# A change to a kernel

A Trainium2 kernel in raw Bass. Each change is traced through the code before it is run; then its result is given, and at the end why.

## The inputs

From the reference program:

~~~python
D_MODEL = 1024
BATCH = 1
SEQ = 128
DEPTH = 2
DEC_BATCH = 1
DEC_SEQ = 128
PAST_LEN = 128
GRID_W = 64
N_HEADS = 4
QK_NOPE = 128
QK_ROPE = 64
V_DIM = 128
Q_LORA = 384
KV_LORA = 256
POOL_W = 512
POOL_GROUPS = 4
POOL_WINDOWS = (2, 4, 8, 16)
POOL_CH = POOL_W // POOL_GROUPS
D_MIX = N_HEADS * V_DIM + POOL_W
D_IN = Q_LORA + KV_LORA + QK_ROPE + POOL_W
D_FF = 2816
N_EXPERTS = 8
TOP_K = 2
D_FF_EXPERT = 3584
N_DENSE = (DEPTH + 1) // 2
N_MOE = DEPTH // 2
ROPE_BASE = 10000.0
EPS = 1e-6
Q_BLOCK = 128
kernel_name = "hymba_mla_pool_prefix_dit_step"
_drawn_inputs = setup_inputs
def setup_inputs(seed: int = 0) -> dict:
    key = jax.random.key(seed)
    ks = iter(jax.random.split(key, 32))
    f32 = jnp.float32
    def nrm(shape, fan_in, mult=1.0):
        return jax.random.normal(next(ks), shape, f32) * (mult * fan_in ** -0.5)
    def gain(shape):
        return 1.0 + 0.02 * jax.random.normal(next(ks), shape, f32)
    return {
        "x_prompt": jax.random.normal(next(ks), (BATCH, SEQ, D_MODEL), f32),
        "x_sample": jax.random.normal(next(ks), (DEC_BATCH, DEC_SEQ, D_MODEL), f32),
        "c": jax.random.normal(next(ks), (DEC_BATCH, D_MODEL), f32),
        "cache_ckv": jax.random.normal(next(ks), (DEC_BATCH, DEPTH, PAST_LEN, KV_LORA), f32),
        "cache_kpe": jax.random.normal(next(ks), (DEC_BATCH, DEPTH, PAST_LEN, QK_ROPE), f32),
        "c_ctx": jax.random.normal(next(ks), (D_MODEL,), f32),
        "norm1_g": gain((DEPTH, D_MODEL)),
        "norm2_g": gain((DEPTH, D_MODEL)),
        "w_ada": nrm((DEPTH, D_MODEL, 6 * D_MODEL), D_MODEL, 0.5),
        "b_ada": 0.02 * jax.random.normal(next(ks), (DEPTH, 6 * D_MODEL), f32),
        "w_in": nrm((DEPTH, D_MODEL, D_IN), D_MODEL),
        "q_norm_g": gain((DEPTH, Q_LORA)),
        "kv_norm_g": gain((DEPTH, KV_LORA)),
        "w_uq": nrm((DEPTH, Q_LORA, N_HEADS * (QK_NOPE + QK_ROPE)), Q_LORA),
        "w_ukv": nrm((DEPTH, KV_LORA, N_HEADS * (QK_NOPE + V_DIM)), KV_LORA),
        "w_pool": nrm((DEPTH, POOL_GROUPS, POOL_CH, POOL_CH), POOL_CH),
        "pool_scale": gain((DEPTH, POOL_W)),
        "w_out": nrm((DEPTH, D_MIX, D_MODEL), D_MIX),
        "ffn_w_gate": nrm((N_DENSE, D_MODEL, D_FF), D_MODEL),
        "ffn_w_up": nrm((N_DENSE, D_MODEL, D_FF), D_MODEL),
        "ffn_w_down": nrm((N_DENSE, D_FF, D_MODEL), D_FF),
        "moe_w_router": nrm((N_MOE, D_MODEL, N_EXPERTS), D_MODEL),
        "moe_w_gate": nrm((N_MOE, N_EXPERTS, D_MODEL, D_FF_EXPERT), D_MODEL),
        "moe_w_up": nrm((N_MOE, N_EXPERTS, D_MODEL, D_FF_EXPERT), D_MODEL),
        "moe_w_down": nrm((N_MOE, N_EXPERTS, D_FF_EXPERT, D_MODEL), D_FF_EXPERT),
        "final_norm_g": gain((D_MODEL,)),
    }
def setup_inputs(seed=0):
    import zlib
    import numpy as np
    out = dict(_drawn_inputs(seed))
    spreads = {}
    factors = {'cache_kpe': 3.466,
     'norm1_g': 2.874,
     'norm2_g': 3.145,
     'q_norm_g': 7.433,
     'kv_norm_g': 2.89,
     'pool_scale': 5.742,
     'final_norm_g': 2.796}
    for name, (base, spread) in spreads.items():
        noise = np.random.default_rng([zlib.crc32(name.encode()), seed]).standard_normal(out[name].shape)
        drawn = base * np.exp(spread * noise) if base else spread * noise
        out[name] = __import__('jax').numpy.asarray(drawn.astype(out[name].dtype))
    for name, factor in factors.items():
        out[name] = (out[name] * factor).astype(out[name].dtype)
    return out
~~~

## The kernel

This version passes the check below. Parts that the changes do not touch are left out, as marked.

~~~python
import numpy as np
import concourse.bass as bass
from concourse import mybir
from contextlib import ExitStack
D = 1024
T = 128
DEPTH = 2
PAST = 128
GRID_W = 64
NH = 4
NOPE = 128
ROPE = 64
# ... lines 13 to 23 left out
KD = D // 128
KQ = QL // 128
KK = KL // 128
N2 = 2 * T
# ... lines 28 to 50 left out
C_ID, C_ROT, C_COS, C_SIN, C_TRI, C_IOTA, C_CNT = (128 * i for i in range(7))
# ... lines 52 to 55 left out
def constants():
# ... lines 57 to 66 left out
    half = ROPE // 2
    freqs = (ROPE_BASE ** (-np.arange(0, half, 2, dtype=np.float32) / half)).astype(np.float32)
# ... lines 69 to 75 left out
    for g, w in enumerate(POOL_WINDOWS):
        cnt = np.minimum(t + w // 2, T) - np.maximum(t - w // 2, 0)
        out[:, C_CNT + g * 128:C_CNT + (g + 1) * 128] = (1.0 / cnt).astype(np.float32)
# ... lines 79 to 84 stand in the diff
    ("latents", 0): ((4, 5, 6), (6, 7), (0, 0)),
    ("softmax", 0): ((7, 8), (0, 1), (4, 5)),
# ... lines 87 to 96 left out
assert sorted(ADA_PLACE) == list(range(DEPTH * ADA_ITEMS))
def blocks_at(*place):
    return ADA_PLACES[place][0] if place in ADA_PLACES else ()
def before_in_bank(m, what):
    def bank(x):
        return ADA_PLACES[ADA_PLACE[x]][what][x % 2]
    return max((x for x in range(m) if bank(x) == bank(m)), default=None)
def stream():
# ... lines 105 to 107 left out
    for l in range(DEPTH):
# ... lines 109 to 124 left out
STREAM = stream()
# ... lines 126 to 130 left out
def first(kind, l, j):
    return PIECE0[ITEM[kind, l, j]]
# ... lines 133 to 169 left out
    earlier = [x for x in range(i) if E_SLOT[x] == E_SLOT[i]]
# ... lines 171 to 175 left out
def program(nc, ins, consts, y_prompt, y_sample, new_ckv, new_kpe):
# ... lines 177 to 183 left out
    SCALE = float(NOPE + ROPE) ** -0.5
    ctx = ExitStack()
    with ctx:
# ... lines 187 to 200 left out
        xT = sb("xT", 128, KD, N2)
# ... lines 202 to 205 left out
        mod = sb("mod", 128, DEPTH, 48, 2)
        amod = sb("amod", 128, DEPTH, 2, KD, 2)
        mrow = sb("mrow", 128, 2, ADA_COLS)
        rt = sb("rt", 128, 2)
# ... lines 210 to 220 left out
        hT = sq
# ... lines 222 to 229 left out
        hx = sb("hx", 128, KD, 2, N2, dt=f32r)
# ... lines 231 to 277 left out
        ps = ctx.enter_context(nc.psum_tensor("ps", [128, 8, 512], f32))
        in_slot = [sem(f"in_slot{i}") for i in range(ESLOTS)]
        high_ready, low_ready, pieces_used, direct_used = (sem(x) for x in ("high_ready", "low_ready", "pieces_used", "direct_used"))
# ... lines 281 to 288 left out
        normed, h_ready, h_last_ready = sem("normed"), sem("h_ready"), sem("h_last_ready")
        hxh_ready, hx_ready = sem("hxh_ready"), sem("hx_ready")
# ... lines 291 to 308 left out
        ident = cst[:, C_ID:C_ID + 128]
# ... lines 310 to 318 left out
        def shape_of(kind, j):
            if kind == "in":
                return KD, IN_COLS[j][1] - IN_COLS[j][0]
            return {"ada": (KD // 2, ADA_COLS), "out": (KD, 256), "gate": (KD, FC), "up": (KD, FC), "down": (FC // 128, D)}[kind]
        def raw_piece(n, half):
            kind, _, j = STREAM[n]
            k, width = shape_of(kind, j)
            a = slot(n, k, width)
            if kind in ("ada", "down"):
                return a[:, half * k // 2:(half + 1) * k // 2, :]
            if kind == "in" and j == 2 and half:
                return a[:, :, 128:].rearrange("p k (o n) -> p k o n", o=1).to_broadcast([128, KD, 2, ROPE])
            return a[:, :, half * 128:(half + 1) * 128]
# ... lines 332 to 338 left out
        def free(eng, n):
            kind, l, j = STREAM[n]
            if kind == "ada":
                eng.wait_ge(ada_used, 2 * ADA_ITEMS * l + j + 1)
            elif kind in DIRECT:
                eng.wait_ge(direct_used, 4 * l + DIRECT_USED[kind, j])
            else:
                eng.wait_ge(low_ready, PIECE0[n + 1])
        def mod_rows_of(m):
            return ps[:, ADA_PLACES[ADA_PLACE[m]][1][m % 2], :]
        def mod_turned(m):
            return ps[:, ADA_PLACES[ADA_PLACE[m]][2][m % 2], :].rearrange("p (q i x) -> p q i x", q=4, i=4)
        TURNED_BANKS = (3, 4, 5, 6)
        block = ctx.enter_context(nc.Block())
        @block.sync
        def _(sp):
            def by_rows(name):
                return ins[name].rearrange("l (k p) n -> l p k n", p=128)
# ... lines 357 to 368 left out
            for n, (kind, l, j) in enumerate(STREAM):
# ... lines 370 to 372 left out
                if kind == "cache":
# ... lines 374 to 376 left out
                elif kind == "pool":
                    sp.dma_start(slot(n, NG, 128), ins["w_pool"][l].rearrange("g c d -> c g d")).then_inc(s, 16)
                elif kind == "uq":
                    a, b = ((0, 2), (2, KQ))[j]
                    sp.dma_start(slot(n, b - a, NH * (NOPE + ROPE)), w["uq"][l][:, a:b, :]).then_inc(s, 16)
                elif kind == "ukv":
                    sp.dma_start(slot(n, KK, NH * (NOPE + VD)), w["ukv"][l]).then_inc(s, 16)
                elif kind == "ada":
                    b, half = divmod(j, 2)
                    sp.dma_start(slot(n, KD // 2, ADA_COLS), w["ada"][l][:, half * (KD // 2):(half + 1) * (KD // 2), b * ADA_COLS:(b + 1) * ADA_COLS]).then_inc(s, 16)
                elif kind == "down":
                    k = FC // 128
                    sp.dma_start(slot(n, k, D), w["down"][l // 2][:, j * k:(j + 1) * k, :]).then_inc(s, 16)
                else:
                    a, b = IN_COLS[j] if kind == "in" else (j * 256, (j + 1) * 256)
                    sp.dma_start(slot(n, KD, b - a), w[kind][l if kind in ("in", "out") else l // 2][:, :, a:b]).then_inc(s, 16)
            def load(e, i):
# ... lines 394 to 401 left out
                else:
                    k = 512 // width
                    for half, w in enumerate((e_gate, e_up)):
                        src = w[one, :, j * k:(j + 1) * k, E_COL[s]:E_COL[s] + 2 * width].rearrange("o p k n -> (o p) k n")
                        sp.dma_start(to[:, half * SLOT // 2:(half + 1) * SLOT // 2].rearrange("p (k n) -> p k n", k=k), src).then_inc(arrives, 16)
            def rest(e, rnd):
                joined = E_ITEM["d", 0, 0]
                for i in range(E_FIRST, E_ITEMS):
                    if i == joined - 1 and i >= E_FIRST:
                        sp.wait_ge(pieces_used, (e + NE * rnd) * E_ITEMS + (MP0 + max(before_in_slot(i), before_in_slot(joined))))
                    elif i != joined or i == E_FIRST:
                        sp.wait_ge(pieces_used, (e + NE * rnd) * E_ITEMS + (MP0 + before_in_slot(i)))
                    load(e, i)
            def first_of_next(e, k):
                for i in range(E_FIRST):
                    sp.wait_ge(pieces_used, k * E_ITEMS + (MP0 + E_ITEMS + before_in_slot(i)))
# ... lines 418 to 423 left out
            for i in range(E_FIRST):
# ... lines 425 to 429 left out
                else:
                    sp.wait_ge(pieces_used, MP0)
# ... lines 432 to 445 left out
            sp.wait_ge(stored, 16 * (2 + 2 * DEPTH))
        @block.gpsimd
        def _(pool):
            step = Steps(pool, pool_step)
            nc.gpsimd.memset(silu_c[:, :, :], 0.0).then_inc(silu_zero, 1)
            nc.gpsimd.memset(ones[:, :], 1.0).then_inc(ones_set, 1)
            pool.wait_ge(xT_done, 1)
# ... lines 453 to 459 stand in the diff
                    dst = (wa, wb)[g % 2]
                    n = TP - w + 1
                    for gg in range(g, NG):
                        last = nc.gpsimd.tensor_tensor(dst[:, gg, :, 0:n], src[:, gg, :, 0:n], src[:, gg, :, w // 2:w // 2 + n], ALU.add)
                    step(last)
                    cnt = cst[:, C_CNT + g * 128:C_CNT + (g + 1) * 128]
                    for b in range(2):
                        last = nc.gpsimd.tensor_tensor(poolT[:, g, b * T:(b + 1) * T], dst[:, g, b, PAD - w // 2:PAD - w // 2 + T], cnt, ALU.mult)
                    step(last)
                    for b in range(2):
                        last = nc.gpsimd.tensor_tensor(poolT[:, g, b * T:(b + 1) * T], poolT[:, g, b * T:(b + 1) * T], up[:, g, b, PAD:PAD + T], ALU.subtract)
                    if g == NG - 1:
                        last.then_inc(pool_ready, 1)
# ... lines 473 to 478 stand in the diff
            nc.gpsimd.memset(hm[:, 1, :], 0.0)
            nc.gpsimd.memset(acc[:, :, :], 0.0).then_inc(moe_zero, 1)
        @block.scalar
        def _(act):
# ... lines 483 to 488 left out
            def upto(q_end):
                for q in range(split[0], min(q_end, MP0)):
                    n = next(n for n in range(N0) if PIECE0[n + 1] > q)
                    half = q - PIECE0[n]
                    if half == 0:
                        act.wait_ge(in_slot[n % SLOTS], ARRIVED[n])
                    if q >= PIECES:
                        act.wait_ge(pieces_used, q - PIECES + 1)
                    raw = raw_piece(n, half)
                    A(next(halves(q, raw)), raw, ACT.Copy).then_inc(high_ready, 1)
# ... lines 499 to 504 left out
            def squares(t, pairs):
                for r in pairs:
                    act.wait_ge(x_ready, 4 * t + r + 1)
                    A(sq[:, 2 * r:2 * r + 2, :], xT[:, 2 * r:2 * r + 2, :], ACT.Square).then_inc(sq_ready, 1)
                    squared[0] += 1
            def norm_a(t):
                squares(t, range(squared[0] - 4 * t, 4))
                act.wait_ge(ms_ready, t + 1)
# ... lines 513 to 528 stand in the diff
                    act.wait_ge(modT_done, m - 1)
                A(mrow[:, m % 2, :], mod_rows_of(m), ACT.Copy).then_inc(mrow_ready, 1)
            for m in blocks_at("start", 0):
# ... lines 532 to 536 left out
            def mixer(l):
                if l:
                    upto(min(first("in", l, 0) + AHEAD, within("down", 0, FSTEPS - 1)))
# ... lines 540 to 543 left out
                norm_b(2 * l)
# ... lines 545 to 548 left out
                act.wait_ge(pieces_used, end("in", l, 2))
                A(cqT[:, 0:2, :], ps[:, 1, :], ACT.Copy)
                A(cqT[:, 2, :], ps[:, 2, 0:N2], ACT.Copy)
                A(kpe_raw, ps[:, 2, N2:2 * N2], ACT.Copy)
                step(A(rqk, ps[:, 3, :], ACT.Copy))
# ... lines 554 to 561 left out
                A(qT[:, 0:2, :], ps[:, 4, :], ACT.Copy)
                A(qT[:, 2:4, :], ps[:, 5, :], ACT.Copy)
                A(qpe, ps[:, 3, :], ACT.Copy).then_inc(qraw_ready, 1)
# ... lines 565 to 571 left out
                for h in range(NH):
                    for b, (a, z) in enumerate(((0, T), (T, 3 * T))):
                        last = A(p[:, h, a:z], ps[:, 4 + h, a:z], ACT.Exp, bias=stat[:, 8 + 2 * h + b:9 + 2 * h + b],
                                 scale=SCALE, accum_out=stat[:, 16 + 2 * h + b:17 + 2 * h + b])
# ... lines 576 to 580 left out
                A(pT[:, 1, :], ps[:, 2, 0:3 * 128], ACT.Copy).then_inc(pT_low_ready, 1)
# ... lines 582 to 587 left out
                A(hx[:, 2:4, 0, :], ps[:, 5, :].rearrange("p (h t) -> p h t", h=2), ACT.Copy).then_inc(oh_ready, 1)
# ... lines 589 to 591 left out
                A(kv_out[:, :], ps[:, 3, 0:KL + ROPE], ACT.Copy).then_inc(kv_out_ready, 1)
# ... lines 593 to 610 left out
            for c in range(FSTEPS):
# ... lines 612 to 614 left out
                act.wait_ge(pieces_used, end("gate", 0, c))
# ... lines 616 to 622 left out
                if c >= 2:
                    act.wait_ge(pieces_used, end("down", 0, c - 2))
                A(fx[:, c % 2, :, 0, :], fh[:, c % 2, :].rearrange("p (k t) -> p k t", t=N2), ACT.Copy).then_inc(fxh_ready, 1)
# ... lines 626 to 634 left out
            A(h2[:, 1, 512:1024], ps[:, 3, :], ACT.Copy).then_inc(h2_ready, 1)
            def take_xg(n):
                act.wait_ge(gat_done, n)
                A(xg[:, 0:4, :], ps[:, GATHER_BANK, 0:4 * CAP].rearrange("p (k t) -> p k t", k=4), ACT.Copy).then_inc(xg_first_ready, 1)
            def take_Y():
                A(Y[0:CAP, 0:512], ps[0:CAP, 3, :], ACT.Copy)
                A(Y[0:64, 512:1024], ps[0:64, 4, :], ACT.Copy).then_inc(Y_even_ready, 1)
            def experts(rnd):
# ... lines 643 to 648 left out
                def expert(e):
                    k = e + NE * rnd
                    act.wait_ge(pieces_used, k * E_ITEMS + MP0)
                    take_Y()
                    for s, width in enumerate(E_WIDTH):
                        act.wait_ge(pieces_used, k * E_ITEMS + (MP0 + GATE_UP_END[s]))
# ... lines 655 to 658 left out
                        A(hT_first[:, 0:n, :], ps[:, TURN_BANK, 0:width].rearrange("p (n t) -> p n t", n=n), ACT.Copy).then_inc(ehT_first_ready, 1)
# ... lines 660 to 662 left out
                act.wait_ge(pieces_used, NE * (rnd + 1) * E_ITEMS + MP0)
# ... lines 664 to 670 left out
            norm_a(2 * DEPTH)
            act.wait_ge(outT_done, 1)
            for b in range(2):
                A(yout[:, b * D:b * D + 512], ps[:, 1 + 2 * b, :], ACT.Copy).then_inc(y_first_ready, 1)
        @block.vector
        def _(dve):
# ... lines 677 to 680 left out
            def upto(q_end):
                for q in range(split[0], min(q_end, MP0)):
                    n = next(n for n in range(N0) if PIECE0[n + 1] > q)
                    raw = raw_piece(n, q - PIECE0[n])
                    hi, lo = halves(q, raw)
                    dve.wait_ge(high_ready, q + 1)
                    V.tensor_tensor(lo, raw, hi, ALU.subtract).then_inc(low_ready, 1)
# ... lines 688 to 691 left out
            for q in range(2):
                for b in range(2):
                    last = V.tensor_copy(xT[:, 4 * q:4 * q + 4, b * T:(b + 1) * T], ps[:, 1 + 2 * b + q, :].rearrange("p (k t) -> p k t", k=4))
            last.then_inc(x_ready, 4)
            dve.wait_ge(vecT_ready, 1)
            def norm_a(t, blocks=()):
                dve.wait_ge(ss_done, t + 1)
                V.tensor_scalar(rt[:, :], ps[:, 0, 0:2], 1.0 / D, EPS, ALU.mult, ALU.add).then_inc(ms_ready, 1)
                dve.wait_ge(rt_ready, t + 1)
                V.reciprocal(rt[:, :], rt[:, :]).then_inc(rs_ready, 1)
                for m in blocks:
                    take_mod(m)
                dve.wait_ge(rs_done, t + 1)
                rs = ps[:, 0, 256:512]
                if t == 2 * DEPTH:
# ... lines 707 to 728 stand in the diff
                step(V.reduce_sum(msum[:, m % 2, :, :], mod_turned(m)[:, :, :, 0:2].rearrange("p q i c -> p q c i"), AX.X))
                bias = vecT[:, V_BADA + 48 * l + 4 * j:V_BADA + 48 * l + 4 * j + 4].rearrange("p (m o) -> p m o", o=1).to_broadcast([128, 4, 2])
                V.tensor_tensor(mod[:, l, 4 * j:4 * j + 4, :], msum[:, m % 2, :, :], bias, ALU.add).then_inc(mod_ready, 1)
            def take_amod(l, i):
                dve.wait_ge(mod_ready, l * ADA_ITEMS + 6 * i + 4)
                sc, vg = ((8, V_N1), (32, V_N2))[i]
                g = vecT[:, vg + KD * l:vg + KD * (l + 1)].rearrange("p (m o) -> p m o", o=1).to_broadcast([128, KD, 2])
                V.scalar_tensor_tensor(amod[:, l, i, :, :], mod[:, l, sc:sc + KD, :], 1.0, g, ALU.add, ALU.mult).then_inc(amod_ready, 1)
# ... lines 737 to 744 left out
            def residual(l, i, k, src):
                for b in range(2):
                    x = xT[:, k, b * T:(b + 1) * T]
                    last = V.scalar_tensor_tensor(x, src(k, b), mod[:, l, 24 * i + 16 + k, b:b + 1], x, ALU.mult, ALU.add)
# ... lines 749 to 752 left out
            def mixer(l):
                if l:
                    upto(min(first("in", l, 0) + AHEAD, within("down", 0, FSTEPS - 1)))
                    take_amod(l, 0)
                    norm_a(2 * l)
                norm_b(2 * l)
# ... lines 759 to 761 left out
                if l:
                    dve.wait_ge(pieces_used, end("down", 0, FSTEPS - 1))
# ... lines 764 to 769 left out
                dve.wait_ge(pieces_used, end("in", l, 4))
# ... lines 771 to 778 left out
                V.tensor_scalar(rtqk[:, 2:4], ps[:, 1, 2:4], 1.0 / KL, EPS, ALU.mult, ALU.add).then_inc(msqk_ready, 1)
# ... lines 780 to 785 left out
                V.tensor_tensor(kpeT[:, T:2 * T], kpeT[:, T:2 * T], rope_t[:, 0, :], ALU.add).then_inc(kpe_ready, 1)
# ... lines 787 to 799 left out
                V.tensor_tensor(q2[:, :, T:], q2[:, :, T:], rope_t, ALU.add).then_inc(qpe_ready, 1)
# ... lines 801 to 813 left out
                V.tensor_scalar(stat[:, 8:16], stat[:, 0:8], -SCALE, None, ALU.mult).then_inc(nmx_ready, 1)
# ... lines 815 to 817 left out
                V.tensor_tensor(p[:, :, 0:T], p[:, :, 0:T], ri[:, :, 0:1].to_broadcast([128, NH, T]), ALU.mult)
                V.tensor_tensor(p[:, :, T:], p[:, :, T:], ri[:, :, 1:2].to_broadcast([128, NH, 2 * T]), ALU.mult).then_inc(pn_ready, 1)
# ... lines 820 to 828 left out
                for g in range(NG):
                    last = V.scalar_tensor_tensor(hx[:, NH + g, 1, :], ps[:, 6 + g // 2, (g % 2) * N2:(g % 2 + 1) * N2],
                                                  vecT[:, V_PS + NG * l + g:V_PS + NG * l + g + 1], hx[:, NH + g, 0, :], ALU.mult, ALU.subtract)
                last.then_inc(pooledl_ready, 1)
                dve.wait_ge(oh_ready, l + 1)
                for i in range(2):
                    last = V.tensor_tensor(hx[:, 2 * i:2 * i + 2, 1, :], ps[:, 4 + i, :].rearrange("p (h t) -> p h t", h=2), hx[:, 2 * i:2 * i + 2, 0, :], ALU.subtract)
                last.then_inc(ol_ready, 1)
                for j in range(4):
# ... lines 838 to 841 left out
                    dve.wait_ge(pieces_used, end("out", l, j))
                    for m in (2 * j, 2 * j + 1):
                        residual(l, 0, m, lambda k, b: ps[:, k // 2, (k % 2) * N2 + b * T:(k % 2) * N2 + (b + 1) * T])
                for m in blocks_at("out", l)[-1:]:
                    take_mod(m)
                take_amod(l, 1)
# ... lines 848 to 854 stand in the diff
            for c in range(FSTEPS):
                if c == 0:
                    upto(end("up", 0, c))
# ... lines 858 to 860 left out
                dve.wait_ge(pieces_used, end("up", 0, c))
                dve.wait_ge(fsg_ready, c + 1)
                V.tensor_tensor(fh[:, c % 2, :], fsg[:, c % 2, :], ps[:, 1, :], ALU.mult).then_inc(fh_ready, 1)
                dve.wait_ge(fxh_ready, c + 1)
                dve.wait_ge(fh_ready, c + 1)
                V.tensor_tensor(fx[:, c % 2, :, 1, :], fh[:, c % 2, :].rearrange("p (k t) -> p k t", t=N2), fx[:, c % 2, :, 0, :], ALU.subtract).then_inc(fx_ready, 1)
# ... lines 867 to 871 left out
            dve.wait_ge(pieces_used, end("down", 0, FSTEPS - 1))
            for k in range(KD):
                residual(0, 1, k, lambda k, b: ps[:, 2 + k // 2, (k % 2) * N2 + b * T:(k % 2) * N2 + (b + 1) * T])
# ... lines 875 to 883 left out
            last = V.tensor_tensor(stat[:, 24:26], rt8[:, :, 1], rt8[:, :, 0], ALU.subtract)
# ... lines 885 to 892 left out
            V.tensor_tensor(oh[:, 2, :, :], oh[:, 0, :, :], oh[:, 1, :, :], ALU.add).then_inc(sel_ready, 1)
# ... lines 894 to 907 left out
            def place(rnd):
                if rnd:
                    V.tensor_scalar(oh[:, 0, :, :], oh[:, 0, :, :], -float(CAP), None, ALU.add).then_inc(shift_ready, 1)
# ... lines 911 to 941 left out
            def add_up(done):
                for r, bank in enumerate(COMBINE_BANKS):
                    dve.wait_ge(cmb_done, done + (r + 1))
                    a = acc[:, 2 * r:2 * r + 2, :]
                    V.tensor_tensor(a, a, ps[:, bank, :].rearrange("p (k t) -> p k t", k=2), ALU.add).then_inc(acc_ready, 1)
            def experts(rnd):
# ... lines 948 to 952 left out
                def expert(e):
                    k = e + NE * rnd
                    add_Y(k + (rnd + 1))
                    for s, width in enumerate(E_WIDTH):
                        dve.wait_ge(esg_ready, k * NSTEP + (s + 2))
                        V.tensor_tensor(hm[:, 0, 0:width], sg[:, 0, 0:width], ps[:, 1, 0:width], ALU.mult)
                        V.tensor_tensor(hm[0:64, 1, 0:width], sg[0:64, 1, 0:width], ps[64:128, 2, 0:width], ALU.mult).then_inc(eh_ready, 1)
# ... lines 960 to 977 left out
            norm_a(2 * DEPTH)
# ... lines 979 to 982 left out
        def _(pe):
            mm = nc.tensor.matmul
            def arrived(kind, l, j):
                n = ITEM[kind, l, j]
                pe.wait_ge(in_slot[n % SLOTS], ARRIVED[n])
                return n
            def piece(q, k):
                pe.wait_ge(low_ready, q + 1)
                return tuple(t[:, q % PIECES, :].rearrange("p (k n) -> p k n", k=k) for t in (high, low))
            pe.wait_ge(small_in, 16 * 10)
            for a, r in ((0, 128), (1, V_B_ROWS)):
                last = nc.tensor.transpose(ps[:, 0, 128 * a:128 * a + r], vrow[0:r, a, :], ident[0:r, 0:r])
            last.then_inc(vecT_done, 1)
            pe.wait_ge(x_in, 32)
            for b in range(2):
                for k in range(KD):
                    last = nc.tensor.transpose(ps[:, 1 + 2 * b + k // 4, (k % 4) * 128:(k % 4 + 1) * 128], xin[:, b, k * 128:(k + 1) * 128], ident)
            last.then_inc(xT_done, 1)
            pe.wait_ge(ones_set, 1)
            def norm(t):
                if t == 0:
                    pe.wait_ge(vecT_ready, 1)
                for k in range(KD):
                    if k % 2 == 0:
                        pe.wait_ge(sq_ready, 4 * t + k // 2 + 1)
                    for b in range(2):
                        last = mm(ps[:, 0, b:b + 1], sq[:, k, b * T:(b + 1) * T], ones[:, 0:1], start=k == 0 and b == 0, stop=k == KD - 1, skip_group_check=True)
                last.then_inc(ss_done, 1)
            def spread(t):
                pe.wait_ge(rs_ready, t + 1)
                for b in range(2):
                    last = mm(ps[:, 0, 256 + b * T:256 + (b + 1) * T], rt[:, b:b + 1].to_broadcast([128, 128]), ident, start=True, stop=True)
                last.then_inc(rs_done, 1)
            pe.wait_ge(silu_ready, 1)
            def mod_rows(m):
                before = before_in_bank(m, 1)
                if before is not None:
                    pe.wait_ge(mrow_ready, before + 1)
                for half, (l, j) in enumerate(ada_items(m)):
                    w = slot(arrived("ada", l, j), KD // 2, ADA_COLS)
                    for i in range(4):
                        k = 4 * half + i
                        last = mm(mod_rows_of(m)[32 * i:32 * i + 32, :], silu_c[:, k, :], w[:, i, :], start=half == 0, stop=half == 1)
                    last.then_inc(ada_used, 1)
            def turn_mod(m):
# ... lines 1028 to 1031 left out
                for q in range(4):
                    last = nc.tensor.transpose(mod_turned(m)[:, q, :, :].rearrange("p i x -> p (i x)"), mrow[:, m % 2, q * 128:(q + 1) * 128], ident)
                last.then_inc(modT_done, 1)
            def modulation(blocks):
                for m in blocks:
# ... lines 1037 to 1039 left out
                        spread(0)
                    mod_rows(m)
                    if m != blocks[0]:
# ... lines 1043 to 1053 stand in the diff
                        pe.wait_ge(ol_ready, 2)
                    xh, xl = hx[:, k, 0, :], hx[:, k, 1, :]
                    mm(out, hi[:, k, :], xh, start=n == 0, stop=False)
                    mm(out, hi[:, k, :], xl, start=False, stop=False)
                    last = mm(out, lo[:, k, :], xh, start=False, stop=n == KD - 1)
                last.then_inc(pieces_used, 1)
            def half_bank(bank, half):
                return ps[:, bank, half * N2:(half + 1) * N2]
            def direct(out, ws, x):
                for k, w in enumerate(ws):
                    last = mm(out, w, x[:, k, :], start=k == 0, stop=k == len(ws) - 1)
                return last
            def mixer(l):
                gap = blocks_at("start", l) if l else ()
                if l:
                    mod_rows(gap[0])
                    norm(2 * l)
# ... lines 1071 to 1077 stand in the diff
                    pe.wait_ge(x_ready, 4)
                cache = slot(arrived("cache", l, 0), 3, 128)
                for m in range(3):
                    last = nc.tensor.transpose(ps[:, 3, m * 128:(m + 1) * 128], cache[:, m, :], ident)
                last.then_inc(direct_used, 1)
# ... lines 1083 to 1089 stand in the diff
                for m in range(KQ + KK):
                    for b in range(2):
                        a = 2 * (m >= KQ) + b
                        last = mm(ps[:, 1, a:a + 1], sqqk[:, m, b * T:(b + 1) * T], ones[:, 0:1], start=m == 0 and b == 0, stop=m in (KQ - 1, KQ + KK - 1), skip_group_check=True)
                last.then_inc(ssqk_done, 1)
                rot = cst[:, C_ROT:C_ROT + 128]
                mm(ps[:, 2, 0:T], rot, kpe_raw[:, T:], start=True, stop=True).then_inc(kpe_rot_done, 1)
# ... lines 1097 to 1099 left out
                for a in range(4):
                    last = mm(ps[:, 3, a * 128:(a + 1) * 128], rtqk[:, a:a + 1].to_broadcast([128, 128]), ident, start=True, stop=True)
# ... lines 1102 to 1109 left out
                for h in range(NH):
                    a = h * (NOPE + ROPE)
                    direct(half_bank(4 + h // 2, h % 2), [w[:, a:a + NOPE] for w in wq], cqT)
                for h in range(NH):
                    a, pp = h * (NOPE + ROPE) + NOPE, slice(64 * (h % 2), 64 * (h % 2) + 64)
                    last = direct(ps[pp, 3, h // 2 * N2:(h // 2 + 1) * N2], [w[:, a:a + ROPE] for w in wq], cqT)
# ... lines 1116 to 1121 left out
                mm(ps[:, 2, 0:N2], rot, q2[:, :, T:], start=True, stop=True).then_inc(qpe_rot_done, 1)
# ... lines 1123 to 1172 left out
                nc.tensor.transpose(ps[:, 3, KL:KL + ROPE], kpe_raw[0:ROPE, 0:T], ident[0:ROPE, 0:ROPE]).then_inc(kv_outT_done, 1)
                pe.wait_ge(pooledl_ready, l + 1)
                for m in range(KD):
# ... lines 1176 to 1179 left out
                    project(half_bank(m // 2, m % 2), first("out", l, m // 2) + m % 2, OUT_ORDER)
# ... lines 1181 to 1196 left out
            def ffn_down(c):
                pe.wait_ge(fx_ready, c + 1)
                for k in range(FC // 128):
                    hi, lo = piece(first("down", 0, c) + k, 1)
                    xh, xl = fx[:, c % 2, k, 0, :], fx[:, c % 2, k, 1, :]
                    for m in range(KD):
                        o = half_bank(2 + m // 2, m % 2)
                        a, z = c == 0 and k == 0 and m % 2 == 0, c == FSTEPS - 1 and k == FC // 128 - 1
                        mc = slice(m * 128, (m + 1) * 128)
                        mm(o, hi[:, 0, mc], xh, start=a, stop=False, skip_group_check=True)
                        mm(o, hi[:, 0, mc], xl, start=False, stop=False, skip_group_check=True)
                        last = mm(o, lo[:, 0, mc], xh, start=False, stop=z, skip_group_check=True)
                    last.then_inc(pieces_used, 1)
            for c in range(FSTEPS):
# ... lines 1211 to 1218 stand in the diff
                            turn_mod(m)
                for m in blocks_at("norm", 0)[3:] if c == 0 else blocks_at("ffn", c):
                    turn_mod(m)
                if c == 1:
                    pe.wait_ge(mod_ready, blocks_at("norm", 0)[-1] + 1)
                if c:
# ... lines 1225 to 1232 stand in the diff
                    last = mm(ps[:, 4, b * NE:(b + 1) * NE], hT[:, k, b * T:(b + 1) * T], wr[:, k, :], start=k == 0, stop=k == KD - 1)
            last.then_inc(logits_done, 1)
            for b in range(2):
                for k in range(KD):
                    last = nc.tensor.transpose(ps[:, 2 * b + k // 4, (k % 4) * 128:(k % 4 + 1) * 128], hT[:, k, b * T:(b + 1) * T], ident)
# ... lines 1238 to 1240 left out
            mm(ps[:, 5, 0:NE], tri, oh[:, 2, 0, :], start=True, stop=True)
            mm(ps[:, 5, NE:2 * NE], tri, oh[:, 2, 1, :], start=True, stop=False)
            mm(ps[:, 5, NE:2 * NE], ones[:, :], oh[:, 2, 0, :], start=False, stop=True)
            for b in range(2):
                last = mm(ps[:, 5, 2 * NE:3 * NE], ones[:, :], oh[:, 2, b, :], start=b == 0, stop=b == 1)
            last.then_inc(rank_done, 1)
            def gather(e):
                for m in range(KD):
                    for b in range(2):
                        rhs = P[:, e, b, :] if isinstance(e, int) else P[:, bass.ds(e, 1), b, :].rearrange("p o t -> p (o t)")
                        last = mm(ps[:, GATHER_BANK + m // 4, (m % 4) * CAP:(m % 4 + 1) * CAP], h2[:, b, m * 128:(m + 1) * 128], rhs, start=b == 0, stop=b == 1)
                last.then_inc(gat_done, 1)
            def combine(e, hidden=None):
                for r, bank in enumerate(COMBINE_BANKS):
                    if hidden is not None and r == 3:
                        pe.wait_ge(eh_ready, hidden)
                    for q in range(2):
                        m = 2 * r + q
                        rhs = PgT[0:CAP, e, :, :] if isinstance(e, int) else PgT[0:CAP, bass.ds(e, 1), :, :].rearrange("p o b t -> p (o b) t")
                        last = mm(half_bank(bank, q), Y[0:CAP, m * 128:(m + 1) * 128], rhs, start=True, stop=True)
# ... lines 1261 to 1264 left out
            def experts(rnd):
# ... lines 1266 to 1280 left out
                def expert(e):
# ... lines 1282 to 1285 left out
                    def gate_up(s, j):
# ... lines 1287 to 1297 left out
                        last.then_inc(pieces_used, 1)
# ... lines 1299 to 1306 left out
                    def down(s, i):
# ... lines 1308 to 1312 left out
                        for odd, half, g, bank, group in DOWN:
                            u = 3 * c + g
                            h = (hT_first[:, 2 * n + odd, 32 * u:32 * u + 32] if u < 4 else hT_last[:, 2 * n + odd, 32 * (u - 4):32 * (u - 4) + 32])
                            last = mm(ps[32 * group:32 * group + 32, bank, :], h, w[:, odd, 512 * half:512 * (half + 1)],
                                      start=(s, i) == (0, 0), stop=(s, i) == (NSTEP - 1, 2 * E_WIDTH[s] // 256 - 1))
                        last.then_inc(pieces_used, 1)
                    wait_xg(k + (rnd + 1))
                    for i, (what, s, j) in enumerate(EXPERT):
# ... lines 1321 to 1329 left out
                        elif what == "d" and s < NSTEP - 1 and j == 2 * E_WIDTH[s] // 256 - 1:
# ... lines 1331 to 1345 left out
            with pe.If(more > 0):
                for rnd in range(1, ROUNDS):
                    experts(rnd)
# ... lines 1349 to 1355 stand in the diff
OVER_LIMIT = float(CAP)
_INS = ["x_prompt", "x_sample", "c", "cache_ckv", "cache_kpe", "c_ctx", "norm1_g", "norm2_g", "w_ada", "b_ada", "w_in",
        "q_norm_g", "kv_norm_g", "w_uq", "w_ukv", "w_pool", "pool_scale", "w_out", "ffn_w_gate", "ffn_w_up", "ffn_w_down",
        "moe_w_router", "moe_w_gate", "moe_w_up", "moe_w_down", "final_norm_g"]
_OUTS = [(1, T, D), (1, T, D), (1, DEPTH, T, KL), (1, DEPTH, T, ROPE)]
def kernel(**inputs):
# ... lines 1362 to 1366 left out
    for name in _INS:
        a = np.ascontiguousarray(inputs[name])
        arrays[f"in_{name}"] = a
        aps[name] = nc.dram_tensor(f"in_{name}", a.shape, f32, kind="ExternalInput").ap()
    arrays["in_constants"] = constants()
    consts = nc.dram_tensor("in_constants", (128, C_COLS), f32, kind="ExternalInput").ap()
    outs = [nc.dram_tensor(f"out_{i}", s, f32, kind="ExternalOutput").ap() for i, s in enumerate(_OUTS)]
# ... lines 1374 to 1376 left out
~~~

## The check

Each version is built for the chip and then run in the instruction-level simulator with its race detector on. The run must end, and the outputs must be finite and agree with the reference within bounds. A version can fail by a data race, a semaphore race, a deadlock, NaN or inf, wrong values, a read of memory that it has not written, or a refusal by the build. The simulator fills memory that was never written with NaN and refuses most reads of bytes that still belong to an earlier tile.

## Change 1, to the kernel above

~~~diff
--- before.py
+++ after.py
@@ -79,6 +79,8 @@
     return out
 DIRECT = ("cache", "uq", "ukv", "pool", "ada")
 OUT_ORDER = (4, 5, 6, 7, 0, 1, 2, 3)
+QUARTERS = (0, 2, 1, 3)
+NORM_ORDER = (0, 1, 4, 5, 2, 3, 6, 7)
 IN_COLS = ((0, 256), (256, 512), (512, QL + KL + ROPE), (704, 960), (960, 1216))
 ADA_PLACES = {
     ("start", 0): ((0, 1, 2, 3), (6, 7), (5, 5)),
@@ -453,7 +455,13 @@
             nc.gpsimd.memset(up, 0.0).then_inc(pads_set, 1)
             wa = win[:, 0, :].rearrange("p (g b t) -> p g b t", g=NG, b=2)
             wb = win[:, 1, :].rearrange("p (g b t) -> p g b t", g=NG, b=2)
+            def low_halves(t):
+                for n, q in enumerate(QUARTERS):
+                    x = slice(2 * q, 2 * q + 2)
+                    pool.wait_ge(hxh_ready, 4 * t + n + 1)
+                    nc.gpsimd.tensor_tensor(hx[:, x, 1, :], hT[:, x, :], hx[:, x, 0, :], ALU.subtract).then_inc(hx_ready, 1)
             for l in range(DEPTH):
+                low_halves(2 * l)
                 pool.wait_ge(u_ready, l + 1)
                 src = up
                 for g, w in enumerate(POOL_WINDOWS):
@@ -473,6 +481,8 @@
                     else:
                         step(last)
                     src = dst
+                if l == 0:
+                    low_halves(1)
             pool.wait_ge(h2T_done, 1)
             nc.gpsimd.memset(P[:, NE, :, :], 0.0)
             nc.gpsimd.memset(PgT[:, 0, :, :], 0.0)
@@ -513,16 +523,24 @@
                 A(rt[:, :], rt[:, :], ACT.Sqrt).then_inc(rt_ready, 1)
             def norm_b(t, halves_too=True):
                 l, i = divmod(t, 2)
-                act.wait_ge(normed, 2 * t + 1)
                 act.wait_ge(amod_ready, t + 1)
-                for k in range(KD // 2, KD):
-                    for b in range(2):
-                        x = hT[:, k, b * T:(b + 1) * T]
-                        last = A(x, x, ACT.Identity, bias=mod[:, l, 24 * i + k, b:b + 1], scale=amod[:, l, i, k, b:b + 1])
-                last.then_inc(h_last_ready, 1)
-                for q in range(2 if halves_too else 0):
-                    act.wait_ge((h_ready, h_last_ready)[q], t + 1)
-                    A(hx[:, 4 * q:4 * q + 4, 0, :], hT[:, 4 * q:4 * q + 4, :], ACT.Copy).then_inc(hxh_ready, 1)
+                def scale(q, order):
+                    act.wait_ge(normed, 4 * t + order)
+                    for k in (2 * q, 2 * q + 1):
+                        for b in range(2):
+                            x = hT[:, k, b * T:(b + 1) * T]
+                            last = A(x, x, ACT.Identity, bias=mod[:, l, 24 * i + k, b:b + 1], scale=amod[:, l, i, k, b:b + 1])
+                    last.then_inc(h_last_ready, 1)
+                def high_half(q, ready, n):
+                    if halves_too:
+                        act.wait_ge(ready, n)
+                        A(hx[:, 2 * q:2 * q + 2, 0, :], hT[:, 2 * q:2 * q + 2, :], ACT.Copy).then_inc(hxh_ready, 1)
+                scale(2, 1)
+                high_half(0, h_ready, 2 * t + 1)
+                scale(3, 3)
+                high_half(2, h_last_ready, 2 * t + 1)
+                high_half(1, h_ready, 2 * t + 2)
+                high_half(3, h_last_ready, 2 * t + 2)
             def take_rows(m):
                 act.wait_ge(ada_used, 2 * m + 2)
                 if m >= 2:
@@ -707,22 +725,25 @@
                     for k in range(KD):
                         V.scalar_tensor_tensor(hT[:, k, :], xT[:, k, :], vecT[:, V_FIN + k:V_FIN + k + 1], rs, ALU.mult, ALU.mult).then_inc(h_ready, 1)
                 else:
-                    for q in (1, 0):
-                        x = slice(4 * q, 4 * q + 4)
-                        V.tensor_tensor(hT[:, x, :], xT[:, x, :], rs.rearrange("p (o t) -> p o t", o=1).to_broadcast([128, 4, N2]), ALU.mult).then_inc(normed, 1)
-                    dve.wait_ge(normed, 2 * t + 2)
-            def norm_b(t, halves_too=True):
+                    for q in (2, 0, 3, 1) if t == 0 else (2, 0):
+                        by_token(q)
+            def by_token(q):
+                x, rs = slice(2 * q, 2 * q + 2), ps[:, 0, 256:512]
+                V.tensor_tensor(hT[:, x, :], xT[:, x, :], rs.rearrange("p (o t) -> p o t", o=1).to_broadcast([128, 2, N2]), ALU.mult).then_inc(normed, 1)
+            def norm_b(t):
                 l, i = divmod(t, 2)
-                for k in range(KD // 2):
-                    for b in range(2):
-                        x = hT[:, k, b * T:(b + 1) * T]
-                        last = V.tensor_scalar(x, x, amod[:, l, i, k, b:b + 1], mod[:, l, 24 * i + k, b:b + 1], ALU.mult, ALU.add)
-                last.then_inc(h_ready, 1)
-                if halves_too:
-                    for q in range(2):
-                        dve.wait_ge(hxh_ready, 2 * t + q + 1)
-                        x = slice(4 * q, 4 * q + 4)
-                        V.tensor_tensor(hx[:, x, 1, :], hT[:, x, :], hx[:, x, 0, :], ALU.subtract).then_inc(hx_ready, 1)
+                def scale(q, order):
+                    dve.wait_ge(normed, 4 * t + order)
+                    for k in (2 * q, 2 * q + 1):
+                        for b in range(2):
+                            x = hT[:, k, b * T:(b + 1) * T]
+                            last = V.tensor_scalar(x, x, amod[:, l, i, k, b:b + 1], mod[:, l, 24 * i + k, b:b + 1], ALU.mult, ALU.add)
+                    last.then_inc(h_ready, 1)
+                scale(0, 2)
+                if t:
+                    by_token(3)
+                    by_token(1)
+                scale(1, 4)
             def take_mod(m):
                 l, j = divmod(m, ADA_ITEMS)
                 dve.wait_ge(modT_done, m + 1)
@@ -848,7 +869,7 @@
                 upto(end("gate", 0, 0) if l == 0 else MP0)
                 gap = blocks_at("norm", l)
                 norm_a(2 * l + 1, gap[:1])
-                norm_b(2 * l + 1, l == 0)
+                norm_b(2 * l + 1)
                 for m in gap[1:2]:
                     take_mod(m)
             mixer(0)
@@ -1043,11 +1064,22 @@
                         turn_mod(m - 1)
             modulation(blocks_at("start", 0))
             turn_mod(blocks_at("start", 0)[-1])
-            def project(out, q, order, waits=None):
+            def project_two(bank, q, t):
+                pieces = (piece(q, KD), piece(q + 1, KD))
+                for n, k in enumerate(NORM_ORDER):
+                    if n % 2 == 0:
+                        pe.wait_ge(hx_ready, 4 * t + n // 2 + 1)
+                    xh, xl = hx[:, k, 0, :], hx[:, k, 1, :]
+                    for half, (hi, lo) in enumerate(pieces):
+                        out = half_bank(bank, half)
+                        mm(out, hi[:, k, :], xh, start=n == 0 and half == 0, stop=False, skip_group_check=True)
+                        mm(out, hi[:, k, :], xl, start=False, stop=False, skip_group_check=True)
+                        last = mm(out, lo[:, k, :], xh, start=False, stop=n == KD - 1, skip_group_check=True)
+                        if n == KD - 1:
+                            last.then_inc(pieces_used, 1)
+            def project(out, q, order):
                 hi, lo = piece(q, KD)
                 for n, k in enumerate(order):
-                    if waits and k % 4 == 0:
-                        pe.wait_ge(hx_ready, waits + k // 4)
                     if order == OUT_ORDER and n == KD // 2 and q == first("out", 0, 0):
                         pe.wait_ge(ol_ready, 1)
                     if order == OUT_ORDER and n == KD // 2 and q == first("out", 1, 0):
@@ -1071,7 +1103,7 @@
                     spread(2 * l)
                     mod_rows(gap[1])
                     mod_rows(gap[2])
-                    pe.wait_ge(normed, 2 * (2 * l) + 2)
+                    pe.wait_ge(normed, 4 * (2 * l) + 4)
                     turn_mod(gap[0])
                     pe.wait_ge(x_ready, 4 * (2 * l + 1))
                 else:
@@ -1083,7 +1115,10 @@
                 for i, (bank, half) in enumerate(((1, 0), (1, 1), (2, 0), (3, 0), (3, 1), (2, 1), (4, 0), (4, 1), (5, 0), (5, 1))):
                     if i == 3:
                         pe.wait_ge(cacheT_ready, l + 1)
-                    project(half_bank(bank, half), first("in", l, 0) + i, range(KD), (4 * l + 1) if i == 0 else None)
+                    if i == 0:
+                        project_two(bank, first("in", l, 0), 2 * l)
+                    elif i > 1:
+                        project(half_bank(bank, half), first("in", l, 0) + i, range(KD))
                     for m in gap[i + 1:i + 2]:
                         turn_mod(m)
                 pe.wait_ge(sqqk_ready, l + 1)
@@ -1211,8 +1246,11 @@
                 for w, kind in enumerate(("gate", "up")):
                     if c:
                         pe.wait_ge((fsg_ready, fh_ready)[w], c)
-                    for m in range(2):
-                        project(half_bank(w, m), first(kind, 0, c) + m, range(KD), 3 if c == 0 and w == 0 and m == 0 else None)
+                    if c == 0 and w == 0:
+                        project_two(w, first(kind, 0, c), 1)
+                    else:
+                        for m in range(2):
+                            project(half_bank(w, m), first(kind, 0, c) + m, range(KD))
                     if w == 0:
                         modulation(blocks_at("ffn", c))
                         for m in blocks_at("norm", 0)[2:3] if c == 0 else ():
@@ -1225,8 +1263,8 @@
                     ffn_down(c - 1)
             ffn_down(FSTEPS - 1)
             mixer(1)
-            pe.wait_ge(h_ready, 4)
-            pe.wait_ge(h_last_ready, 4)
+            pe.wait_ge(h_ready, 2 * 4)
+            pe.wait_ge(h_last_ready, 2 * 4)
             pe.wait_ge(router_in, 16)
             for b in range(2):
                 for k in range(KD):
@@ -1349,7 +1387,7 @@
             norm(2 * DEPTH)
             spread(2 * DEPTH)
             for k in range(KD):
-                pe.wait_ge(h_ready, 2 * DEPTH + k + 1)
+                pe.wait_ge(h_ready, 2 * 2 * DEPTH + k + 1)
                 for b in range(2):
                     last = nc.tensor.transpose(ps[:, 1 + 2 * b + k // 4, (k % 4) * 128:(k % 4 + 1) * 128], hT[:, k, b * T:(b + 1) * T], ident)
             last.then_inc(outT_done, 1)
~~~

### Trace

1. Hunks in order.
 - Constants: `QUARTERS` and `NORM_ORDER` are added.
 - Pool: `low_halves(t)` takes over the low-half subtract of `hx`, waiting on `hxh_ready` and incrementing `hx_ready`. It is called for t = 0, 1, 2.
 - Scalar `norm_b`: works by quarters, with four `hxh_ready` and two `h_last_ready` increments per norm.
 - Vector: `by_token(q)` reads PSUM bank 0, columns 256:512, and increments `normed` four times per norm. For t > 0, two of those calls sit inside `norm_b`, after `scale(0, 2)`. `h_ready` rises twice per norm. The caller of `norm_b` loses an argument.
 - TensorE: `project_two` fills both halves of one bank from two pieces. `project` loses its `waits`. The `normed`, `h_ready` and `h_last_ready` constants change. The first two input projections go to bank 1, and the first two gate projections go to bank 0.
 - Final transposes: the `h_ready` constant changes.

2. Counts of `normed`. Only Vector increments it, four times per t. For t = 0 the order is 2, 0, 3, 1, giving 1, 2, 3, 4. For t = 1, quarters 2 and 0 give 5 and 6, then `by_token(3)` gives 7 and `by_token(1)` gives 8. Scalar `scale(2, 1)` waits for 5 and `scale(3, 3)` for 7. Vector `scale(0, 2)` waits for 6 and `scale(1, 4)` for 8. Each wait names the quarter it consumes. At t = 2, `pe.wait_ge(normed, 4 * (2 * l) + 4)` is 12, which is all four.

3. Counts of `h_ready` and `h_last_ready`. Two each for t = 0..3 make 8, matching `2 * 4`. In the final norm `h_ready` goes from 9 to 16, matching `2 * 2 * DEPTH + k + 1` for k = 0..7. At t = 3, `halves_too` false on Scalar suppresses the copies, and Pool calls no `low_halves(3)`, so those two agree.

4. Counts of `hxh_ready` and `hx_ready`. Scalar copies quarters 0, 2, 1, 3, the order of `QUARTERS`. Pool waits for 4t+1..4t+4 in that order, and TensorE consumes pairs (0,1), (4,5), (2,3), (6,7), which are quarters 0, 2, 1, 3. At t = 2 the last value is 12 on both sides.

5. Could Pool deadlock? Its order is low_halves(0), pooling 0, low_halves(1), low_halves(2), pooling 1. TensorE needs low_halves(0) before it produces the pool inputs, and pooling 0 ends in `pool_ready` before the out projection that precedes t = 1. That order matches the flow of the program. Vector's t = 1 or t = 2 norm does not wait on Pool. No cycle appears.

6. Does Pool's write of `hx` low race with earlier readers? For t = 1 the readers are the out projections. Vector's residual waits `pieces_used, end("out", l, j)`, then comes `h_ready`, then the Scalar copy, then `hxh_ready`, then Pool. The chain holds. For t = 2 the chain runs through `end("down", 0, FSTEPS - 1)`. Pool's read of `hT` comes before the next squares: TensorE waits for all four `hx_ready`, its `pieces_used` gates the residuals, and those gate `x_ready`. The operands are SBUF only, which Pool may access.

7. `project_two` accumulation. Only the very first matmul of the bank has `start` true. By the Trainium skill's PSUM page, this clears the written bits of the whole bank in the touched quadrants, so half 1's first matmul without start finds clear bits and overwrites. Half 0's later matmuls accumulate. A start on half 1 would have lost half 0; the code avoids it. The two `pieces_used` increments come after the last matmuls of half 0 and half 1 in turn, and matmuls complete in program order. The value of `PIECES` is not printed.

8. Who still reads bank 0 when the matmuls start? At t = 0 and t = 2 the target is bank 1. At t = 0 all four `by_token` calls also precede `scale(0, 2)`, and at t = 2 TensorE waits for `normed` 12. At t = 1 the call is `project_two(w, first(kind, 0, c), 1)` with w = 0, so the target is bank 0: columns 0:256 for half 0 and 256:512 for half 1. The factor row `rs = ps[:, 0, 256:512]` lies in exactly that second half.

9. What orders the two at t = 1? The first matmul waits `hx_ready` 4·1+0+1 = 5. That comes from Pool after `hxh_ready` 5, which comes from Scalar's `high_half(0, h_ready, 2 * t + 1)` after `h_ready` 3. Vector raises `h_ready` to 3 at the end of `scale(0, 2)`, and only after that issues `by_token(3)` and `by_token(1)`, both reading bank 0, columns 256:512. Scalar has passed only `normed` 5 through `scale(2, 1)`; `scale(3, 3)` comes after the copy of quarter 0. So `hx_ready` 5 implies neither `normed` 7 nor 8.

10. Could the pieces close it? `piece(q, KD)` and `piece(q + 1, KD)` wait on `low_ready`. Vector has made these by the end of `upto(end("gate", 0, 0) ...)`, before `norm_a`. They are older than the reads and order nothing here. `if c:` skips the `fsg_ready` wait at c = 0. The old code waited `hx_ready` 3, produced by Vector after both normalising reads, so the old wait protected bank 0; the new first wait does not.

11. Could an unseen line close it? Lines 1181 to 1196 hold the TensorE side of the norm and are left out, as are the waits of `turn_mod`. A turn of a modulation block whose rows Scalar takes only after `norm_b` would order it; this cannot be decided from the print. A `normed` wait there would be unchanged by the diff, so its old value for t = 1, 4, would be met already after t = 0. `take_mod(gap[0])` stands in `norm_a` before the reads and gives no order either.

12. How near is the overlap? Vector still has two 512-element PSUM reads, near 0.65 µs each. The other path is a Scalar copy of 512 near 0.6 µs and a Pool two-input subtract of 512, above 1 µs. Timing may keep them apart, but no semaphore does. The skill's PSUM page adds that TensorE writing while Vector reads one bank and quadrant is a collision whatever the columns; here even the columns coincide.

13. Weighing. Counts, accumulation flags and the Pool hand-over close. The open place is bank 0 at t = 1: gate matmuls start on `hx_ready` 5 while `by_token(3)` and `by_token(1)` may still read the factor row. The forecast is a data race reported there, with the left-out TensorE waits before the gate as the main doubt.

Verdict before the run: it fails with a data race (chance of passing: 33 in 100).

### Result

The version failed with a data race.

~~~text
PsumBankConflict: PSUM bank conflict (core 0): PE WRITE(ps) and the earlier DVE READ(ps) both use PSUM bank 0, partitions 0-31, and nothing orders them: the earlier instruction is DVE instruction #125 and engine PE is only synchronized with DVE instructions through #123.
Prior Instruction I-2920 : DVE TensorTensor out=[dt.float32@sq_55_set+512:[[2048, 128], [1, 512]]] in=[dt.float32@xT_54_set+512:[[2048, 128], [1, 512]], dt.float32@ps_set+256:[[4096, 128], [0, 2], [1, 256]]] op=AluOpType.mult  update:S[normed]++1
Current Instruction I-4682 :  PE Matmult wait:S[hx_ready]>=5 out=[dt.float32@ps_set:[[4096, 128], [1, 256]]] in=[dt.float32r@hx_72_set:[[4096, 128], [1, 256]], dt.float32r@high_50_set+4096:[[7168, 128], [1, 128]]] start_tensor_calc=True stop_tensor_calc=False tile_size=(128, 128) tile_position=(0, 0) 
~~~

## Trying a fix

Step 9 found it: PE's `hx_ready` 5 orders DVE only through #123. The message's read #125, with `xT` offset 512 and `ps` offset 256, is `by_token(1)`, which raises `normed` to 8. The conflicting Matmult is the first gate write into bank 0.

~~~diff
--- before.py
+++ after.py
@@ -1248,4 +1248,5 @@
                         pe.wait_ge((fsg_ready, fh_ready)[w], c)
                     if c == 0 and w == 0:
+                        pe.wait_ge(normed, 4 * 1 + 4)
                         project_two(w, first(kind, 0, c), 1)
                     else:
~~~

`normed` 8 is raised by the last of the two late reads of bank 0, so the gate writes come after both. Vector reaches it without needing the gate results, so no cycle appears, and increments for t = 2 come after this wait. At t = 0 and t = 2 the target is bank 1; at t = 3 `h_ready` 8 covers the reads. The remaining risk is a fault in left-out lines that this one hid. Chance of passing: 86 in 100.

The patched version passed the check.

The run confirms that a PE wait for `normed` 8 before the gate removes the conflict, and no second fault shows; the patched version was not run on a chip. It cures the fault. It takes away only the overlap of the first gate matmuls with `by_token(3)` and `by_token(1)`, which in bank 0 is the fault itself; the quarter waits in `project_two` stay. Holding the factor row in a bank that the gate does not write is another place to mend.

## Why change 1 failed

The deciding rule is in the Trainium skill's PSUM page: TensorE writing while VectorE reads one bank and quadrant collides, whatever the columns. Before the change, `hx_ready` 3 came from Vector itself, after both normalising reads and `dve.wait_ge(normed, 2 * t + 2)`. A chip would be exposed too: a collision if the accesses overlap, and half 1 also overwrites the row. Whether the timing makes them meet was not run.

The trace in hindsight. The forecast was right. Step 9 decided it, with step 8 naming the bank.

Step 11 rested on left-out TensorE lines. The failing run settles that doubt: nothing unseen orders the gate's first write after the read. Step 7 left `PIECES` open; the message's `high` row of 7168 elements, at 1024 per piece, gives 7 slots. Step 12's durations are estimates, and whether the accesses overlap on a chip was not run. The trace named no second fault, and the patched version showed none.

To carry over. When a norm is split into quarters so that a consumer can start on the first one, check every PSUM bank that the consumer writes against reads issued after the first quarter's signal, including the row of scale factors for the later quarters.
